# Transformer layer with gated recurrence, latent attention and convolutional feed-forward

A Trainium2 kernel in Tile, and a series of changes to it. Each change is traced through the code, then its result is given.

The kernel runs one layer over 1024 prefix positions and eight sample sequences of 16 positions, with 128 channels per partition tile. The operands of most large fp32 matmuls are split into a rounded half and a remainder, and `mm3` adds three products into a PSUM bank of tag `mm` or `bg`. Generators such as `hgrn`, `latent_q`, `rope_q` and `sample_mla` are advanced by `step` between the groups of the main loops, so their instructions stand between those of the projections and of `scores`. Tiles come from tags with fixed slots: 24 for `u`, twelve for `b`, five for `s`, seven for `w`, and four PSUM banks each for `mm` and `bg`. Data dependencies are ordered by generated semaphores, and a slot passes on after the last access to its tile.

## The inputs

The reference program's inputs, by name, type and shape:

~~~text
x_prompt: float32 [1, 1024, 1024]
x_sample: float32 [8, 16, 1024]
c_prompt: float32 [1, 1024]
c_sample: float32 [8, 1024]
cache_kv_latent: float32 [1, 8, 1024, 256]
cache_k_rope: float32 [1, 8, 1024, 64]
state_hgrn: float32 [1, 8, 4, 128, 128]
state_ffn_conv: float32 [1, 8, 2, 2816]
w_ada: float32 [1, 1024, 6144]
b_ada: float32 [1, 6144]
norm_mix_gain: float32 [1, 1024]
w_in: float32 [1, 1024, 2752]
hg_lb_logits: float32 [2, 512]
hg_norm_gain: float32 [1, 128]
mla_q_norm_gain: float32 [1, 384]
mla_kv_norm_gain: float32 [1, 256]
w_uq: float32 [1, 384, 768]
w_uk: float32 [1, 256, 4, 128]
w_uv: float32 [1, 256, 4, 128]
w_out: float32 [1, 1024, 1024]
norm_ffn_gain: float32 [1, 1024]
w_up: float32 [1, 1024, 5632]
conv_w: float32 [1, 3, 2816]
conv_b: float32 [1, 2816]
w_down: float32 [1, 2816, 1024]
final_norm_gain: float32 [1024]
~~~

## The kernel

This version passes the check below. Parts that the changes do not touch are left out, as marked.

~~~python
import math
from contextlib import ExitStack
import numpy as np
import concourse.bacc as bacc
import concourse.bass as bass
import concourse.tile as tile
from concourse import mybir
from concourse.bass_utils import run_bass_kernel_spmd
F32 = mybir.dt.float32
F32R = mybir.dt.float32r
U8 = mybir.dt.uint8
AF = mybir.ActivationFunctionType
ALU = mybir.AluOpType
AX = mybir.AxisListType
P = 128
DM = 1024
SEQ = 1024
NB = 8
DS = 16
NSMP = NB * DS
T = SEQ + NSMP
PAST = 1024
HH = 4
QL = 384
KVL = 256
ROPE = 64
DFF = 2816
NFF = DFF // P
EPS = 1e-6
SCALE = (128 + 64) ** -0.5
HSCALE = 128 ** -0.5
KT = DM // P
TG = 384
NTG = 3
NT = T // P
EXT = 2 + SEQ + NB * (DS + 2)
CV = EXT - 2
NEG = -3.0e38
SH1, SC1, G1, SH2, SC2, G2 = range(6)
ADA_BLOCKS = (
# ... lines 41 to 45 left out
V_BADA = 0
V_GMIX = 48
V_GFFN = 56
V_GFIN = 64
V_QG = 72
V_KVG = 75
V_HGG = 77
V_LB = 78
V_CW = 86
V_CB = 152
NV = 174
LEVELS = (0, 1, 2, 4, 8, 16)
# ... lines 58 to 72 left out
def _rope_tables():
    half = ROPE // 2
    inv = (10000.0 ** (-np.arange(half) / half)).astype(np.float32)
    pos = np.concatenate([np.arange(SEQ), np.tile(PAST + np.arange(DS), NB)]).astype(np.float32)
    ang = (pos[None, :] * inv[:, None]).astype(np.float32)
    cos = np.cos(ang.astype(np.float64)).astype(np.float32)
    sin = np.sin(ang.astype(np.float64)).astype(np.float32)
    return np.tile(cos, (4, 1)), np.concatenate([-sin, sin, -sin, sin], 0)
def layout(i):
# ... lines 82 to 94 left out
    w = g["w_in"][0]
    def unit(a):
        return a.reshape(a.shape[0] // P, P, a.shape[1]).transpose(1, 0, 2)
    def cols(a, o, n=P):
        return unit(a[:, o:o + n])
# ... lines 100 to 125 left out
    def ch(a):
        return a.reshape(-1, P).T
# ... lines 128 to 133 left out
    for j in range(4):
        for b in range(9):
            sel[32 * j + b, b] = 1
    bm = (np.arange(P)[:, None] // DS == np.arange(NB)[None, :]).astype(f)
    r["cst"] = c(np.concatenate([np.eye(P, dtype=f), np.ones((P, P), f), sel, bm], 1))
    r["msk"] = _masks()
    co, si = _rope_tables()
    r["rope"] = c(np.stack([co, si]))
    return r
OUTS = {
    "y": (KT, P, T),
    "lat_o": (2, P, T),
    "kpe_o": (ROPE, T),
    "sp_o": (HH, P, P),
    "ss_o": (HH, P, NB, P),
    "cv_o": (P, NFF, 9, 2),
}
def unlayout(o):
    y = o["y"].reshape(DM, T).T
    lat = o["lat_o"].reshape(KVL, T).T
    kpe = o["kpe_o"].T
    cv = o["cv_o"].transpose(2, 3, 1, 0).reshape(9, 2, DFF)
    c = np.ascontiguousarray
    return (
        c(y[:SEQ]).reshape(1, SEQ, DM),
        c(y[SEQ:]).reshape(NB, DS, DM),
        c(lat[:SEQ]).reshape(1, 1, SEQ, KVL),
        c(kpe[:SEQ]).reshape(1, 1, SEQ, ROPE),
        c(o["sp_o"]).reshape(1, 1, HH, P, P),
        c(cv[:1]).reshape(1, 1, 2, DFF),
        c(lat[SEQ:]).reshape(1, NB, DS, KVL),
        c(kpe[SEQ:]).reshape(1, NB, DS, ROPE),
        c(o["ss_o"].transpose(2, 0, 1, 3)).reshape(1, NB, HH, P, P),
        c(cv[1:]).reshape(1, NB, 2, DFF),
    )
class Layer:
    def __init__(self, tc, I, O, ctx):
        self.tc, self.nc, self.I, self.O = tc, tc.nc, I, O
        e = ctx.enter_context
        self.cp = e(tc.tile_pool(name="cp", bufs=1))
        self.wp = e(tc.tile_pool(name="wp", bufs=1))
        self.up = e(tc.tile_pool(name="up", bufs=1))
        self.pp = e(tc.tile_pool(name="pp", bufs=1, space=bass.MemoryType.PSUM))
        self.dp = e(tc.tile_pool(name="dp", bufs=1, space=bass.MemoryType.DRAM))
        self.n = 0
        self.lab = "k"
        self.bg, self.slow = [], []
    def name(self, s):
        self.n += 1
        import sys
        f = sys._getframe(2).f_code.co_name
        return f"{f}_{s}{self.n}"
    def u(self, shape=(P, T), dt=F32, s="u"):
        return self.up.tile(list(shape), dt, tag="u", bufs=24, name=self.name(s))
    def b(self, shape=(P, T), dt=F32, s="b"):
        return self.up.tile(list(shape), dt, tag="b", bufs=12, name=self.name(s))
    def s(self, shape, dt=F32):
        return self.up.tile(list(shape), dt, tag="s", bufs=5, name=self.name("s"))
    def t(self, n=1, k="t"):
        return self.up.tile([P, n], F32, tag="t", bufs=12, name=self.name(k))
    def ps(self, tag="mm"):
        return self.pp.tile([P, 512], F32, tag=tag, bufs=4, name=self.name(tag))
    def const(self, shape, dt=F32):
        return self.cp.tile(list(shape), dt, name=self.name("c"))
    def step(self, n):
        for _ in range(n):
            self.advance(self.bg)
        for _ in range(2):
            self.advance(self.slow)
    def advance(self, gens):
        for g in list(gens):
            if next(g, self) is self:
                gens.remove(g)
    def drain(self, gens=None):
        while gens or (gens is None and self.bg):
            self.advance(gens or self.bg)
    def wload(self, src, shape, eng=None):
        nc = self.nc
        raw, hi, lo = self.w(shape), self.w(shape, F32R), self.w(shape, F32R)
        nc.sync.dma_start(raw, src)
        nc.scalar.copy(hi, raw)
        (eng or nc.gpsimd).tensor_sub(lo, raw, hi.bitcast(F32))
        return hi, lo
    def w(self, shape, dt=F32):
        return self.wp.tile(list(shape), dt, tag="w", bufs=7, name=self.name("w"))
    def split(self, hi, lo, raw):
        self.nc.scalar.copy(hi, raw)
        self.nc.vector.tensor_sub(lo, raw, hi.bitcast(F32))
    def mm3(self, out, w, x, start, stop):
        mm = self.nc.tensor.matmul
        mm(out, lhsT=w[0], rhs=x[0], start=start, stop=False)
        mm(out, lhsT=w[0], rhs=x[1], start=False, stop=False)
        mm(out, lhsT=w[1], rhs=x[0], start=False, stop=stop)
    def rstd(self, r, v, l):
        nc = self.nc
        nc.scalar.activation(l, v, AF.Ln)
        nc.scalar.activation(r, l, AF.Exp, scale=-0.5)
        nc.vector.tensor_mul(l, r, r)
        nc.vector.scalar_tensor_tensor(l, v, -0.5, l, op0=ALU.mult, op1=ALU.mult)
        nc.vector.scalar_tensor_tensor(r, l, 1.5, r, op0=ALU.add, op1=ALU.mult)
    def ms(self, v, sq, n, tag="bg"):
        nc = self.nc
        w = sq.shape[-1]
        for o in range(0, w, 512):
            m = min(512, w - o)
            p = self.ps(tag)
            nc.tensor.matmul(p[:, :m], lhsT=self.ones, rhs=sq[:, o:o + m], start=True, stop=True)
            nc.vector.tensor_scalar(v[:, o:o + m], p[:, :m], 1.0 / n, EPS, op0=ALU.mult, op1=ALU.add)
    def explog(self):
        self.tc.keep_in_program_order(self.nc.scalar.preload_act_table_set("natural_log_exp_and_others"))
    def constants(self):
        nc, I = self.nc, self.I
        self.vec = self.const([P, NV])
        cst = self.const([P, 2 * P + 9 + NB])
        self.ident, self.ones = cst[:, :P], cst[:, P:2 * P]
        self.sel, self.bmask = cst[:, 2 * P:2 * P + 9], cst[:, 2 * P + 9:]
# ... lines 250 to 263 left out
        V = self.vec
# ... lines 265 to 278 left out
        nc.vector.tensor_scalar(self.omlb, self.lb, -1.0, 1.0, op0=ALU.mult, op1=ALU.add)
    def ada_load(self, b, new=None):
        w = [(new or self.u)([P, 4, 256], s="wa") for _ in range(2)]
        for i in range(2):
            self.nc.sync.dma_start(w[i], self.I["w_ada"][b, :, 4 * i:4 * i + 4])
        return w
# ... lines 285 to 309 left out
    def ada_rest(self):
        for b in range(8, 24):
            w = self.ada_load(b, self.b)
            yield
            yield from self.ada(b, w)
    def smod(self, m, i):
        return self.mod[:, m, i, 1:9].unsqueeze(2).to_broadcast([P, NB, DS])
    def modulate(self, t, kt, sc, sh, lo, hi):
        nc = self.nc
        n = min(hi, SEQ)
        if n > lo:
            nc.scalar.activation(t[:, lo:n], t[:, lo:n], AF.Identity, bias=self.mod[:, sh, kt, 0:1], scale=self.mod[:, sc, kt, 0:1])
        if hi > SEQ:
            v = t[:, SEQ:T].rearrange("p (b t) -> p b t", t=DS)
            nc.vector.tensor_mul(v, v, self.smod(sc, kt))
            nc.vector.tensor_add(v, v, self.smod(sh, kt))
    def front(self):
# ... lines 327 to 331 left out
        def load(g):
            for kt in range(KT):
                nc.sync.dma_start(xs[kt][:, cs[g]], I["x"][kt, :, cs[g]])
        def stats(g):
            for kt in range(KT):
                self.sumsq(acc[:, cs[g]], xs[kt][:, cs[g]], kt == 0, nc.vector)
            self.ms(v[:, cs[g]], acc[:, cs[g]], DM, "mm")
            self.rstd(r[:, cs[g]], v[:, cs[g]], acc[:, cs[g]])
        load(0)
        ws = [self.wload(I["w_in"][j], [P, KT, P], nc.vector) for j in range(2)]
        stats(0)
        wa = [self.ada_load(0)]
        load(1)
        wa.append(self.ada_load(1))
        load(2)
        h = [(self.u(dt=F32R, s="hh"), self.u(dt=F32R, s="hl")) for _ in range(KT)]
        banks = [self.ps("mm") for _ in range(4)] + [self.ps("bg") for _ in range(2)]
        def prep(kt, g):
            x = xs[kt]
            nc.gpsimd.tensor_mul(x[:, cs[g]], x[:, cs[g]], r[:, cs[g]])
            self.modulate(x, kt, SC1, SH1, TG * g, TG * g + TG)
            self.split(h[kt][0][:, cs[g]], h[kt][1][:, cs[g]], x[:, cs[g]])
        def mult(kt, g):
            for i in range(2):
                self.mm3(banks[3 * i + g][:, :TG], (ws[i][0][:, kt], ws[i][1][:, kt]), (h[kt][0][:, cs[g]], h[kt][1][:, cs[g]]), kt == 0, kt == KT - 1)
        for _ in self.ada(0, wa[0]):
            pass
        for kt in range(KT + 2):
            if kt < KT:
                prep(kt, 0)
            if kt + 2 < KT:
                wa.append(self.ada_load(kt + 2))
            if kt + 1 < KT:
                for _ in self.ada(kt + 1, wa[kt + 1]):
                    pass
            if kt < KT:
                mult(kt, 0)
            if kt < 2:
                stats(kt + 1)
            for g in (1, 2):
                if 0 <= kt - g < KT:
                    prep(kt - g, g)
                    mult(kt - g, g)
        self.h = h
        outs = []
        for i in range(2):
            o = self.u(s="po")
            for g in range(NTG):
                nc.scalar.copy(o[:, TG * g:TG * g + TG], banks[3 * i + g][:, :TG])
            outs.append(o)
        return outs
    def unit(self, j, scale=None, steps=3, new=None):
        nc = self.nc
        w = self.wload(self.I["w_in"][j], [P, KT, P])
        o = (new or self.u)(s="po")
        for g in range(NTG):
            c = slice(TG * g, TG * g + TG)
            p = self.ps()
            for kt in range(KT):
                hi, lo = self.h[kt]
                self.mm3(p[:, :TG], (w[0][:, kt], w[1][:, kt]), (hi[:, c], lo[:, c]), kt == 0, kt == KT - 1)
            if scale is None:
                nc.scalar.copy(o[:, c], p[:, :TG])
            else:
                nc.scalar.mul(o[:, c], p[:, :TG], scale)
            self.step(steps)
        return o
    def vpair(self, pr, steps=3):
        nc = self.nc
        ws = [self.wload(self.I["w_hi"][pr, :, 4 * i:4 * i + 4], [P, 4, 256]) for i in range(2)]
        vs = [self.u([P, NT, P], s="v") for _ in range(2)]
        for j in range(NT):
            p = self.ps()
# ... lines 405 to 409 left out
            for i in range(2):
                nc.scalar.copy(vs[i][:, j], p[:, P * i:P * i + P])
            if j % 3 == 2:
                self.step(steps)
        return vs
    def hgrn(self, hd, hf, hg, hq, v):
        nc, I = self.nc, self.I
        s0 = self.b([P, NB, P], s="s0")
        nc.sync.dma_start(s0, I["st_h"][hd])
        f, gate = self.b(s="f"), self.b(s="gate")
        nc.scalar.activation(f, hf, AF.Sigmoid)
# ... lines 421 to 431 left out
        A = self.s([P, NT, 32])
        AF_ = self.b([P, NT, P], s="AF")
        nc.gpsimd.memset(AF_, 0.0)
        for li, h in enumerate(LEVELS + (32,)):
# ... lines 436 to 438 left out
            else:
                X = self.b(s="X")
                def vw(a, i):
                    return a[:, :ns].rearrange("p (n two h) -> p n two h", two=2, h=h)[:, :, i]
                if h == 1:
                    nc.gpsimd.tensor_copy(vw(X, 0), vw(k, 0))
# ... lines 445 to 480 left out
        X = self.b([P, 8, 2, 64], s="X")
        def half(a, i):
            return a[:, :SEQ].rearrange("p (j c t) -> p j c t", c=2, t=64)[:, :, i]
# ... lines 484 to 509 left out
        S = self.b([P, 8, P], s="S")
# ... lines 511 to 534 left out
        for o in range(0, NT, 4):
            m = min(4, NT - o)
            pb = self.ps("bg")
            for j in range(o, o + m):
# ... lines 539 to 542 left out
                elif j == 8:
                    for b in range(NB):
# ... lines 545 to 547 left out
                        )
            nc.scalar.copy(ot[:, P * o:P * (o + m)], pb[:, :P * m])
            nc.scalar.activation(sq[:, P * o:P * (o + m)], pb[:, :P * m], AF.Square)
            yield
# ... lines 552 to 559 left out
    def phase_b(self):
        self.mix = [self.dp.tile([P, T], F32, name=self.name("mix")) for _ in range(8)]
        first = self.front()
        vs = [None] * HH
        for hd in range(HH):
            if hd == 0:
                hf, hg = first
            else:
                hf, hg = self.unit(3 * hd), self.unit(3 * hd + 1)
            hq = self.unit(3 * hd + 2, HSCALE)
            if hd % 2 == 0:
                vs[hd], vs[hd + 1] = self.vpair(hd // 2)
            self.drain()
            self.bg.append(self.hgrn(hd, hf, hg, hq, vs[hd]))
            if hd == 0:
                self.slow.append(self.ada_rest())
    def normed(self, tiles, g, n):
        nc, V = self.nc, self.vec
        acc, sq = self.b(s="acc"), self.b(s="sq")
        nc.scalar.activation(acc, tiles[0], AF.Square)
        for t in tiles[1:]:
            nc.scalar.activation(sq, t, AF.Square)
            nc.vector.tensor_add(acc, acc, sq)
        yield
        v, r = self.b(s="v"), sq
        self.ms(v, acc, n)
        yield
        self.rstd(r, v, acc)
        yield
        for i, t in enumerate(tiles):
            nc.vector.scalar_tensor_tensor(t, t, V[:, g + i:g + i + 1], r, op0=ALU.mult, op1=ALU.mult)
    def rope(self, t):
        nc = self.nc
        q = self.b(s="rq")
        for i in range(4):
            d, e = 32 * i, 32 * (i ^ 1)
            nc.sync.dma_start(q[d:d + 32], t[e:e + 32])
        yield
        nc.gpsimd.tensor_mul(t, t, self.cos)
        nc.vector.tensor_mul(q, q, self.sin)
        nc.vector.tensor_add(t, t, q)
        yield
    def latent_q(self, cq):
        yield from self.normed(cq, V_QG, QL)
        for t in cq:
            hi, lo = self.u(dt=F32R, s="cqh"), self.u(dt=F32R, s="cql")
            self.split(hi, lo, t)
            self.cqs.append((hi, lo))
            yield
    def latent_kv(self, lat):
        nc = self.nc
        yield from self.normed(lat, V_KVG, KVL)
        for j, t in enumerate(lat):
            nc.scalar.dma_start(self.O["lat_o"][j], t)
            hi, lo = self.b([P, SEQ], F32R, s="lh"), self.b([P, SEQ], F32R, s="ll")
            self.split(hi, lo, t[:, :SEQ])
            nc.gpsimd.tensor_copy(self.lat_s[:, j], t[:, SEQ:])
            self.lats.append((hi, lo))
            yield
    def rope_k(self, kp):
        nc = self.nc
        yield from self.rope(kp)
        nc.scalar.dma_start(self.O["kpe_o"], kp[:ROPE])
        self.kph, self.kpl = self.b([P, SEQ], F32R, s="kh"), self.b([P, SEQ], F32R, s="kl")
        self.split(self.kph, self.kpl, kp[:, :SEQ])
        nc.gpsimd.tensor_copy(self.kp_s, kp[:, SEQ:])
        yield
    def rope_q(self, h, rr):
        nc = self.nc
        yield from self.rope(rr)
        a, b = self.u([P, SEQ], F32R, s="qs"), self.u([P, SEQ], F32R, s="qs")
        nc.scalar.copy(a[:64], rr[:64, :SEQ])
        nc.vector.tensor_sub(a[64:], rr[:64, :SEQ], a[:64].bitcast(F32))
        nc.scalar.copy(b[64:], rr[64:, :SEQ])
        nc.vector.tensor_sub(b[:64], rr[64:, :SEQ], b[64:].bitcast(F32))
        self.qs[h], self.qs[h + 1] = a, b
        for j in range(2):
            src = rr[64 * j:64 * j + 64, SEQ:].rearrange("p (b t) -> p b t", t=DS)
            for d in range(2):
                nc.vector.tensor_copy(self.qp_s[64 * d:64 * d + 64, :, h + j], src)
        yield
    def mla_in(self):
        nc, I, V = self.nc, self.I, self.vec
        cq = [self.unit(12 + j, steps=4) for j in range(3)]
        kp = self.unit(17, steps=4)
        self.drain()
        self.smp = self.b([P, 7, P], s="smp")
        self.lat_s, self.kp_s, self.qn_s = self.smp[:, :2], self.smp[:, 2], self.smp[:, 3:]
        self.cqs, self.lats = [], []
        self.cos, self.sin = self.b(s="cos"), self.b(s="sin")
        nc.sync.dma_start(self.cos, I["rope"][0])
        nc.sync.dma_start(self.sin, I["rope"][1])
        self.bg.append(self.latent_q(cq))
        lat = [self.unit(15, steps=2, new=self.b)]
        self.drain()
        self.bg.append(self.rope_k(kp))
        lat.append(self.unit(16, steps=2, new=self.b))
        self.drain()
        self.bg.append(self.latent_kv(lat))
        self.q, self.qs = [None] * HH, [None] * HH
        self.qp_s = self.b([P, NB, HH, DS], s="qps")
        order = (4, 0, 1, 5, 2, 3)
        wq = {}
        for n, u in enumerate(order):
            if n % 2 == 0:
                pr = order[n:n + 2]
                raw, hi, lo = self.w([P, 2, 3, P]), self.w([P, 2, 3, P], F32R), self.w([P, 2, 3, P], F32R)
                for i, j in enumerate(pr):
                    nc.sync.dma_start(raw[:, i], I["w_uq"][:, j])
                self.split(hi, lo, raw)
                for i, j in enumerate(pr):
                    wq[j] = (hi[:, i], lo[:, i])
            w = wq[u]
            if u < 4:
                hi, lo = self.u([P, SEQ], F32R, s="qh"), self.u([P, SEQ], F32R, s="ql")
                self.q[u] = (hi, lo)
            else:
                raw = self.u(s="qr")
            for g in range(NTG):
                c = slice(TG * g, TG * g + TG)
                p = self.ps()
                for k in range(3):
                    self.mm3(p[:, :TG], (w[0][:, k], w[1][:, k]), (self.cqs[k][0][:, c], self.cqs[k][1][:, c]), k == 0, k == 2)
                if u >= 4:
                    nc.scalar.copy(raw[:, c], p[:, :TG])
                else:
                    m = min(TG, SEQ - TG * g)
                    c = slice(TG * g, TG * g + m)
                    nc.scalar.copy(hi[:, c], p[:, :m])
                    nc.vector.tensor_sub(lo[:, c], p[:, :m], hi[:, c].bitcast(F32))
                    if m < TG:
                        nc.scalar.copy(self.qn_s[:, u], p[:, m:TG])
                self.step(1)
            if u >= 4:
                self.bg.append(self.rope_q(2 * (u - 4), raw))
        self.drain()
    def keys(self, pr):
        nc = self.nc
        K = []
        for h in (2 * pr, 2 * pr + 1):
            hi, lo = self.u([P, SEQ], F32R, s="Kh"), self.u([P, SEQ], F32R, s="Kl")
            for o in (0, 512):
                p = self.ps()
                for c in range(2):
                    w = [a[:, c, P * h:P * h + P] for a in self.wuk]
                    self.mm3(p, w, [a[:, o:o + 512] for a in self.lats[c]], c == 0, c == 1)
                nc.scalar.copy(hi[:, o:o + 512], p)
                nc.vector.tensor_sub(lo[:, o:o + 512], p, hi[:, o:o + 512].bitcast(F32))
            K.append((hi, lo))
        V = []
        for q in range(2):
            hi, lo = self.u([P, 4, 256], F32R, s="Vh"), self.u([P, 4, 256], F32R, s="Vl")
            for j in range(4):
                p = self.ps()
                o = 512 * q + P * j
                for c in range(2):
                    w = [a[:, c, 256 * pr:256 * pr + 256] for a in self.wuv]
                    self.mm3(p[:, :256], [a[:, o:o + P] for a in self.lats[c]], w, c == 0, c == 1)
                nc.scalar.copy(hi[:, j], p[:, :256])
                nc.vector.tensor_sub(lo[:, j], p[:, :256], hi[:, j].bitcast(F32))
            V.append((hi, lo))
        return K, V
# ... lines 722 to 742 left out
    def scores(self, h, pj, K):
        nc, mm = self.nc, self.nc.tensor.matmul
        qh, ql = self.q[h]
        qs = self.qs[h]
        r0 = 64 * (h % 2)
        Ps = []
        for i in (2 * pj, 2 * pj + 1):
            n = P * (i + 1)
            c = slice(P * i, P * i + P)
            nch = -(-n // 512)
            w = n // nch
            pt = self.w([P, SEQ])
            pieces = []
            for b in range(nch):
                p = self.ps()[:, :w]
                k = slice(w * b, w * b + w)
                mm(p, lhsT=qh[:, c], rhs=K[0][:, k], start=True, stop=False)
                mm(p, lhsT=qh[:, c], rhs=K[1][:, k], start=False, stop=False)
                mm(p, lhsT=ql[:, c], rhs=K[0][:, k], start=False, stop=False)
                mm(p, lhsT=qs[:, c], rhs=self.kph[:, k], start=False, stop=False)
                mm(p, lhsT=qs[r0:r0 + 64, c], rhs=self.kpl[r0:r0 + 64, k], start=False, stop=True)
                pieces.append((p, pt[:, k]))
            nc.vector.memset(pieces[-1][0][:64, w - 64:], NEG)
            l = self.softmax(pieces)
            nc.vector.tensor_scalar_mul(pt[:, :n], pt[:, :n], l)
            Ps.append(pt)
        return Ps
    def values(self, h, pj, Ps, V):
        nc = self.nc
        po = self.ps("bg")
        nk = 2 * pj + 2
        Ts = []
        for k in range(0, nk, 2):
            pb = self.ps("bg")
            last = k == nk - 2
            w = 384 if last else 512
            nc.tensor.transpose(pb[:, 0:128], Ps[0][:, P * k:P * k + P], self.ident)
            nc.tensor.transpose(pb[:, 128:256], Ps[1][:, P * k:P * k + P], self.ident)
            if not last:
                nc.tensor.transpose(pb[:, 256:384], Ps[0][:, P * k + P:P * k + 256], self.ident)
            nc.tensor.transpose(pb[:, w - 128:w], Ps[1][:, P * k + P:P * k + 256], self.ident)
            t = self.b([P, 2, 512], F32R, s="T")
            nc.scalar.copy(t[:, 0, :w], pb[:, :w])
            nc.vector.tensor_sub(t[:, 1, :w], pb[:, :w], t[:, 0, :w].bitcast(F32))
            Ts.append(t)
        for k in range(nk):
            vv = [a[:, k % 4, P * (h % 2):P * (h % 2) + P] for a in V[k // 4]]
            t = Ts[k // 2]
            if k == nk - 1:
                self.mm3(po[:, 128:256], vv, (t[:, 0, 256:384], t[:, 1, 256:384]), False, True)
            else:
                c = slice(256 * (k % 2), 256 * (k % 2) + 256)
                self.mm3(po[:, :256], vv, (t[:, 0, c], t[:, 1, c]), k == 0, False)
        o = self.s([P, 256])
        nc.scalar.copy(o, po[:, :256])
        nc.scalar.dma_start(self.mix[4 + h][:, 256 * pj:256 * pj + 256], o)
    def sample_mla(self):
        nc, I, mm = self.nc, self.I, self.nc.tensor.matmul
        wk = self.b([P, HH, KVL], s="wkT")
        nc.sync.dma_start(wk, I["w_ukT"])
        ql = self.b([P, 2, NB, HH, DS], s="qlat")
        for c in range(2):
            p = self.ps("bg")
            for h in range(HH):
                mm(p[:, P * h:P * h + P], lhsT=wk[:, h, P * c:P * c + P], rhs=self.qn_s[:, h], start=True, stop=True)
            for h in range(HH):
                nc.scalar.copy(ql[:, c, :, h], p[:, P * h:P * h + P].rearrange("p (b t) -> p b t", t=DS))
        ln = self.s([P, KVL])
        p = self.ps("bg")
        for c in range(2):
            nc.tensor.transpose(p[:, P * c:P * c + P], self.lat_s[:, c], self.ident)
        nc.scalar.copy(ln, p[:, :KVL])
        yield
        for pr in range(NB // 2):
            bs = (2 * pr, 2 * pr + 1)
            lT, ln_ = [], []
            kp = self.u([P, PAST], s="kp")
            nc.sync.dma_start(kp, I["kpeT"][pr])
            for b in bs:
                a = [self.u([P, PAST], s="lT") for _ in range(2)]
                for c in range(2):
                    nc.sync.dma_start(a[c], I["latT"][b, :, c])
                lT.append(a)
            for b in bs:
                a = [self.u([P, 4, KVL], s="ln") for _ in range(2)]
                for c in range(2):
                    nc.sync.dma_start(a[c], I["lat"][b, :, 4 * c:4 * c + 4])
                ln_.append(a)
            pt = self.b([P, T], s="Ps")
            nc.gpsimd.memset(pt[:, PAST:], 0.0)
            def score(d, o, w):
                for j, b in enumerate(bs):
                    r = slice(64 * j, 64 * j + 64)
                    if o < PAST:
                        sl = slice(o, o + w)
                        k = [lT[j][c][:, sl] for c in range(2)] + [kp[r, sl]]
                    else:
                        sl = slice(DS * b, DS * b + DS)
                        k = [self.lat_s[:, c, sl] for c in range(2)] + [self.kp_s[r, sl]]
                    for c in range(2):
                        mm(d[r, :w], lhsT=ql[:, c, b], rhs=k[c], start=c == 0, stop=False, tile_position=(0, 64 * j))
                    mm(d[r, :w], lhsT=self.qp_s[r, b], rhs=k[2], start=False, stop=True, tile_position=(64 * j, 64 * j))
            new = self.s([P, DS])
            pb = self.ps("bg")
            score(pb, PAST, DS)
            nc.scalar.copy(new, pb[:, :DS])
            ps = []
            for o in (0, 512):
                ps.append(self.ps("bg"))
                score(ps[-1], o, 512)
                yield
            mx = [self.t() for _ in range(3)]
            for o, a in enumerate((ps[0], ps[1], new)):
                nc.vector.tensor_reduce(mx[o], a, axis=AX.X, op=ALU.max)
            nc.vector.tensor_max(mx[0], mx[0], mx[1])
# ... lines 858 to 860 left out
            for o in range(2):
                nc.scalar.activation(pt[:, 512 * o:512 * o + 512], ps[o], AF.Exp, bias=mx[0], accum_out=ls[o])
            for j, b in enumerate(bs):
                r = slice(64 * j, 64 * j + 64)
                nc.scalar.activation(pt[r, PAST + DS * b:PAST + DS * b + DS], new[r], AF.Exp, bias=mx[0][r], accum_out=ls[2][r])
            nc.vector.tensor_add(ls[0], ls[0], ls[1])
            nc.vector.tensor_add(ls[0], ls[0], ls[2])
            nc.vector.reciprocal(ls[0], ls[0])
            nc.vector.tensor_scalar_mul(pt, pt, ls[0])
            yield
            PT = self.u([P, NT, P], s="PT")
            for o in range(0, NT, 4):
                m = min(4, NT - o)
                pb = self.ps("bg")
                for j in range(m):
                    nc.tensor.transpose(pb[:, P * j:P * j + P], pt[:, P * (o + j):P * (o + j) + P], self.ident)
                nc.scalar.copy(PT[:, o:o + m], pb[:, :P * m].rearrange("p (j t) -> p j t", t=P))
            yield
            po = self.ps("bg")
            for k in range(NT):
                for j in range(2):
                    rhs = ln if k == 8 else ln_[j][k // 4][:, k % 4]
                    mm(po[64 * j:64 * j + 64, :KVL], lhsT=PT[:, k, 64 * j:64 * j + 64], rhs=rhs, start=k == 0, stop=k == NT - 1, tile_position=(0, 64 * j))
            ol = self.s([P, KVL])
            nc.scalar.copy(ol, po[:, :KVL])
            yield
            pb = self.ps("bg")
            for c in range(2):
                nc.tensor.transpose(pb[:, P * c:P * c + P], ol[:, P * c:P * c + P], self.ident)
            for j, b in enumerate(bs):
                for c in range(2):
                    nc.scalar.copy(ql[:, c, b], pb[:, P * c + 64 * j:P * c + 64 * j + 64].rearrange("p (h t) -> p h t", t=DS))
            yield
        wv = self.u([P, 2, 512], s="wv")
        nc.sync.dma_start(wv, I["w_uv"])
        pb = self.ps("bg")
        for h in range(HH):
            for c in range(2):
                mm(pb[:, P * h:P * h + P], lhsT=wv[:, c, P * h:P * h + P], rhs=ql[:, c, :, h], start=c == 0, stop=c == 1)
        os_ = self.u([P, HH, P], s="os")
        nc.scalar.copy(os_, pb.rearrange("p (h t) -> p h t", t=P))
        for h in range(HH):
            nc.scalar.dma_start(self.mix[4 + h][:, SEQ:], os_[:, h])
        yield
    def phase_c(self):
        nc = self.nc
        self.mla_in()
        self.wuk, self.wuv = [], []
        for a, n in ((self.wuk, "w_uk"), (self.wuv, "w_uv")):
            raw, hi, lo = self.w([P, 2, 512]), self.u([P, 2, 512], F32R), self.u([P, 2, 512], F32R)
            nc.sync.dma_start(raw, self.I[n])
            self.split(hi, lo, raw)
            a += [hi, lo]
        pend = None
        for pr in range(2):
            K, V = self.keys(pr)
            if pr == 1:
                self.bg.append(self.sample_mla())
            for i in range(2):
                h = 2 * pr + i
                for pj in range(4):
                    Ps = self.scores(h, pj, K[i])
                    if pend:
                        self.values(*pend)
                    pend = (h, pj, Ps, V)
                    self.step(1)
        self.values(*pend)
    def mixed(self, g):
        nc = self.nc
        ms = []
        for k in range(0, KT, 3):
            n = min(3, KT - k)
            raw, hi, lo = self.u([P, 3, TG], s="mr"), self.u([P, 3, TG], F32R, s="mh"), self.u([P, 3, TG], F32R, s="ml")
            for i in range(n):
                nc.sync.dma_start(raw[:, i], self.mix[k + i][:, TG * g:TG * g + TG])
            self.split(hi[:, :n], lo[:, :n], raw[:, :n])
            ms += [(hi[:, i], lo[:, i]) for i in range(n)]
        return ms
    def proj_out(self, g, ms):
        nc = self.nc
        c = slice(TG * g, TG * g + TG)
        acc = self.s([P, TG])
        for d in range(KT):
            w = self.wload(self.I["w_out"][d], [P, KT, P])
            p = self.ps()
            for k in range(KT):
                self.mm3(p[:, :TG], (w[0][:, k], w[1][:, k]), ms[k], k == 0, k == KT - 1)
            self.residual(self.x2[d], p, d, g, G1)
            self.sumsq(acc, self.x2[d][:, c], d == 0)
            self.step(1)
        return acc
    def sumsq(self, acc, x, first, eng=None):
        nc = self.nc
        eng = eng or nc.gpsimd
        if first:
            nc.scalar.activation(acc, x, AF.Square)
        else:
            sq = self.s([P, TG])
            nc.scalar.activation(sq, x, AF.Square)
            eng.tensor_add(acc, acc, sq)
    def norm2(self, g, acc):
        nc = self.nc
        c = slice(TG * g, TG * g + TG)
        r, v = self.s([P, TG]), self.s([P, TG])
        self.ms(v, acc, DM)
        self.rstd(r, v, acc)
        for d in range(KT):
            t = self.u([P, T], s="t")
            nc.vector.tensor_mul(t[:, c], self.x2[d][:, c], r)
            self.modulate(t, d, SC2, SH2, TG * g, TG * g + TG)
            self.split(self.h2[d][0][:, c], self.h2[d][1][:, c], t[:, c])
    def phase_d(self):
        nc, I = self.nc, self.I
        self.x2 = [self.b(s="x2") for _ in range(KT)]
        for d in range(KT):
            nc.sync.dma_start(self.x2[d], I["x"][d])
        accs = [self.proj_out(g, self.mixed(g)) for g in range(2)]
        self.drain()
        ms = self.mixed(2)
        self.h2 = [(self.u(dt=F32R, s="h2h"), self.u(dt=F32R, s="h2l")) for _ in range(KT)]
        for g in range(2):
            self.norm2(g, accs[g])
        self.norm2(2, self.proj_out(2, ms))
    def residual(self, x2, p, d, g, m):
        nc = self.nc
        lo = TG * g
        hi = min(lo + TG, SEQ)
        nc.vector.scalar_tensor_tensor(x2[:, lo:hi], p[:, :hi - lo], self.mod[:, m, d, 0:1], x2[:, lo:hi], op0=ALU.mult, op1=ALU.add)
        if hi - lo < TG:
            t = self.s([P, P])
            nc.vector.tensor_mul(t.rearrange("p (b t) -> p b t", t=DS), p[:, hi - lo:TG].rearrange("p (b t) -> p b t", t=DS), self.smod(m, d))
            nc.vector.tensor_add(x2[:, SEQ:], x2[:, SEQ:], t)
    def ffn(self):
        nc, I, V = self.nc, self.I, self.vec
        sin, sout = self.s([P, NFF, NB, 2]), self.s([P, NFF, 9, 2])
        nc.sync.dma_start(sin, I["st_c"])
        GR = 2
        for q in range(0, NFF, GR):
            gs = []
            ext, cv, wa, wv, gt, pv = {}, {}, {}, {}, {}, {}
            def up_a(j, gg):
                if j not in ext:
# ... lines 1003 to 1013 left out
            def conv(j):
                e = ext[j]
                nc.gpsimd.tensor_copy(sout[:, j, :8], e[:, SEQ:SEQ + 18 * 8].rearrange("p (n c) -> p n c", c=18)[:, :, :2])
                nc.gpsimd.tensor_copy(sout[:, j, 8], e[:, EXT - 2:])
                c = cv[j] = self.b([P, EXT], s="cv")
                w = [V[:, V_CW + NFF * i + j:V_CW + NFF * i + j + 1] for i in range(3)]
                nc.vector.tensor_scalar(c[:, :CV], e[:, :CV], w[0], V[:, V_CB + j:V_CB + j + 1], op0=ALU.mult, op1=ALU.add)
                for i in (1, 2):
                    nc.vector.scalar_tensor_tensor(c[:, :CV], e[:, i:i + CV], w[i], c[:, :CV], op0=ALU.mult, op1=ALU.add)
                nc.scalar.activation(c[:, :CV], c[:, :CV], AF.Gelu)
            def up_v(j, gg):
                if j not in wv:
                    wv[j] = self.wload(I["w_up"][j, 1], [P, KT, P])
                for g in gg:
                    pv[j, g] = self.ps()
                    self.gemm(pv[j, g], wv[j], g)
# ... lines 1030 to 1077 left out
    def seqs(self, a, o):
        return a[:, SEQ + o:SEQ + o + NB * (DS + 2)].rearrange("p (b t) -> p b t", t=DS + 2)
    def gemm(self, p, w, g):
        c = slice(TG * g, TG * g + TG)
        for k in range(KT):
            self.mm3(p[:, :TG], (w[0][:, k], w[1][:, k]), [a[:, c] for a in self.h2[k]], k == 0, k == KT - 1)
# ... lines 1084 to 1098 left out
def body(tc, I, O):
    with ExitStack() as ctx:
        L = Layer(tc, I, O, ctx)
        L.constants()
        L.phase_b()
        L.phase_c()
        L.phase_d()
        L.ffn()
def kernel(**inputs):
    arrays = layout(inputs)
    nc = bacc.Bacc("TRN2", target_bir_lowering=False, num_devices=1)
    I = {k: nc.dram_tensor(f"in_{k}", a.shape, mybir.dt.from_np(a.dtype), kind="ExternalInput").ap() for k, a in arrays.items()}
    O = {k: nc.dram_tensor(f"out_{k}", list(s), F32, kind="ExternalOutput").ap() for k, s in OUTS.items()}
    with tile.TileContext(nc) as tc:
        body(tc, I, O)
    r = run_bass_kernel_spmd(nc, [{f"in_{k}": a for k, a in arrays.items()}], core_ids=[0])
    return unlayout({k: r.results[0][f"out_{k}"] for k in OUTS})
~~~

## The check

Each version is built for the chip and then run in the instruction-level simulator with its race detector on. The run must end, and the outputs must be finite and agree with the reference within bounds. A version can fail by a data race (a PSUM bank conflict among them), a semaphore race, a deadlock, NaN or inf, wrong values, a read of memory that it has not written, or a refusal by the build. The simulator fills memory that was never written with NaN and refuses most reads of bytes that still belong to an earlier tile. Tile gives a tile its slot at its first write; tiles of one tag take their slots in the order in which the code first writes them, while other ready work may be reordered; a deadlock over slots is found when the kernel is built.

## Change 1, to the kernel above

~~~diff
--- before.py
+++ after.py
@@ -380,10 +380,10 @@
                 nc.scalar.copy(o[:, TG * g:TG * g + TG], banks[3 * i + g][:, :TG])
             outs.append(o)
         return outs
-    def unit(self, j, scale=None, steps=3, new=None):
+    def unit(self, j, scale=None, steps=3):
         nc = self.nc
         w = self.wload(self.I["w_in"][j], [P, KT, P])
-        o = (new or self.u)(s="po")
+        o = self.u(s="po")
         for g in range(NTG):
             c = slice(TG * g, TG * g + TG)
             p = self.ps()
@@ -602,7 +602,7 @@
     def latent_q(self, cq):
         yield from self.normed(cq, V_QG, QL)
         for t in cq:
-            hi, lo = self.u(dt=F32R, s="cqh"), self.u(dt=F32R, s="cql")
+            hi, lo = self.b(dt=F32R, s="cqh"), self.b(dt=F32R, s="cql")
             self.split(hi, lo, t)
             self.cqs.append((hi, lo))
             yield
@@ -650,10 +650,10 @@
         nc.sync.dma_start(self.cos, I["rope"][0])
         nc.sync.dma_start(self.sin, I["rope"][1])
         self.bg.append(self.latent_q(cq))
-        lat = [self.unit(15, steps=2, new=self.b)]
+        lat = [self.unit(15, steps=2)]
         self.drain()
         self.bg.append(self.rope_k(kp))
-        lat.append(self.unit(16, steps=2, new=self.b))
+        lat.append(self.unit(16, steps=2))
         self.drain()
         self.bg.append(self.latent_kv(lat))
         self.q, self.qs = [None] * HH, [None] * HH
@@ -812,6 +812,7 @@
         for c in range(2):
             nc.tensor.transpose(p[:, P * c:P * c + P], self.lat_s[:, c], self.ident)
         nc.scalar.copy(ln, p[:, :KVL])
+        olT = self.b([P, 2, HH, P], s="olT")
         yield
         for pr in range(NB // 2):
             bs = (2 * pr, 2 * pr + 1)
@@ -889,14 +890,14 @@
                 nc.tensor.transpose(pb[:, P * c:P * c + P], ol[:, P * c:P * c + P], self.ident)
             for j, b in enumerate(bs):
                 for c in range(2):
-                    nc.scalar.copy(ql[:, c, b], pb[:, P * c + 64 * j:P * c + 64 * j + 64].rearrange("p (h t) -> p h t", t=DS))
+                    nc.scalar.copy(olT[:, c, :, DS * b:DS * b + DS], pb[:, P * c + 64 * j:P * c + 64 * j + 64].rearrange("p (h t) -> p h t", t=DS))
             yield
         wv = self.u([P, 2, 512], s="wv")
         nc.sync.dma_start(wv, I["w_uv"])
         pb = self.ps("bg")
         for h in range(HH):
             for c in range(2):
-                mm(pb[:, P * h:P * h + P], lhsT=wv[:, c, P * h:P * h + P], rhs=ql[:, c, :, h], start=c == 0, stop=c == 1)
+                mm(pb[:, P * h:P * h + P], lhsT=wv[:, c, P * h:P * h + P], rhs=olT[:, c, h], start=c == 0, stop=c == 1)
         os_ = self.u([P, HH, P], s="os")
         nc.scalar.copy(os_, pb.rearrange("p (h t) -> p h t", t=P))
         for h in range(HH):
~~~

The `cqs` halves move from tag `u` to tag `b`, the `lat` tiles move from `b` to `u`, and `sample_mla` collects its outputs in a new `b` tile, `olT`. Two things are to be checked: whether the twelve `b` slots let `latent_kv` and `rope_q` advance while `cqs` is live, and whether `olT`, `ql`, `smp`, `qp_s` and each later `pt` find `b` slots beside the eight `x2` tiles.

`cos`, `sin` and the six `cqs` halves hold eight `b` slots. `rope_k` adds `kph`, `kpl` and, through `kp_s`, `smp`: eleven. In `latent_kv`, `normed` puts `acc` in the twelfth, and `sq` finds none. `acc` stays, since `nc.vector.tensor_add(acc, acc, sq)` needs `sq`; `smp`, `kph` and `kpl` have later readers in `scores` and `sample_mla`.

`cos` and `sin` wait for `rope_q`, but its `q = self.b(s="rq")` follows `sq` in the order of tag `b`. So its `a` and `b` are not written, and in tag `u` the `hi` of `u` = 1 comes after them. That unit's three groups keep three `mm` banks. `raw` of `u` = 5 comes later still, so its first group keeps the fourth, and its second group has no bank. The remaining groups still have to read `cqs`, so no `cqs` slot goes free and the circle closes.

The second place is short too: eight `x2` with `olT`, `ql`, `smp` and `qp_s` are twelve, with none for `pt`. `mla_in` precedes `phase_d`, so its circle is met first.

Verdict: it deadlocks.

Result: the version deadlocked.

~~~text
DeadlockException: Deadlock detected!
Tile normed_sq554_4672 (needed by I-4674, InstActivation from kernel.py::581) is waiting for a slot of tag 'b' of pool 'up' (bufs=12); all of that tag's slots are held by latent_q_cqh530_4514, latent_q_cqh533_4544, latent_q_cqh535_4548, latent_q_cql531_4515, latent_q_cql534_4545, latent_q_cql536_4549, mla_in_cos516_4426, mla_in_sin517_4427, mla_in_smp515_4425, normed_acc553_4671, rope_k_kh544_4620, rope_k_kl545_4621.
Tile mla_in_mm583_4842 (needed by I-4843, InstMatmult from kernel.py::224) is waiting for a slot of tag 'mm' of pool 'pp' (bufs=4); all of that tag's slots are held by mla_in_mm578_4793, mla_in_mm579_4805, mla_in_mm580_4817, mla_in_mm582_4831.
If the tiles on a line above must be live at the same time, raise bufs= for their tag or give some of them another tag.
[cut]
~~~

## Change 2, to the kernel above

~~~diff
--- before.py
+++ after.py
@@ -923,7 +923,7 @@
                     if pend:
                         self.values(*pend)
                     pend = (h, pj, Ps, V)
-                    self.step(1)
+                    self.step(2)
         self.values(*pend)
     def mixed(self, g):
         nc = self.nc
@@ -941,7 +941,7 @@
         c = slice(TG * g, TG * g + TG)
         acc = self.s([P, TG])
         for d in range(KT):
-            w = self.wload(self.I["w_out"][d], [P, KT, P])
+            w = self.wload(self.I["w_out"][d], [P, KT, P], nc.vector)
             p = self.ps()
             for k in range(KT):
                 self.mm3(p[:, :TG], (w[0][:, k], w[1][:, k]), ms[k], k == 0, k == KT - 1)
~~~

The head loop of `phase_c` calls `self.step(2)` in place of `self.step(1)`, and `proj_out` has VectorE compute the low half of its weights in `wload`. Two things are to be checked: whether the `bg` banks and the `u`, `b` and `s` slots suffice for `sample_mla` and `values` in the new interleaving, and whether `lo` in `proj_out` is complete before `mm3` reads it.

Eight `self.step(2)` calls advance `sample_mla` sixteen times. Even if a pair keeps `ps[0]` and `ps[1]` across a `values` call, that call adds only `po` and one `pb` at a time: four `bg` banks. In tag `b`, `smp`, `qp_s`, `kph`, `kpl`, `wk`, `ql` and `pt` are seven, and `values` writes at most four `T`. In tag `u`, fourteen tiles of `q`, `qs`, `K` and `V` with `kp`, four `lT`, four `ln_` and `PT` are 24.

In `phase_d`, eight `x2` stand beside `smp`, `qp_s`, `ql` and one `pt`: twelve. The next `pt` takes the slot that the transposes of the one before set free. In tag `s`, two `acc`, one `sq`, `ln`, and `new` or `ol` are five.

`wload` ends in `(eng or nc.gpsimd).tensor_sub(lo, raw, hi.bitcast(F32))`. Both inputs are SBUF tiles from partition 0, the same start quadrant that the Trainium skill asks for in "VectorE: DVE Perf Modes". `mm3` reads `lo` as `lhsT=w[1]`, so the generated semaphore holds that matmul until VectorE has finished.

Verdict: it passes the check.

Result: the version passed the check.

## Change 3, to the kernel above

~~~diff
--- before.py
+++ after.py
@@ -650,10 +650,10 @@
         nc.sync.dma_start(self.cos, I["rope"][0])
         nc.sync.dma_start(self.sin, I["rope"][1])
         self.bg.append(self.latent_q(cq))
-        lat = [self.unit(15, steps=2, new=self.b)]
+        lat = [self.unit(15, steps=2)]
         self.drain()
         self.bg.append(self.rope_k(kp))
-        lat.append(self.unit(16, steps=2, new=self.b))
+        lat.append(self.unit(16, steps=2))
         self.drain()
         self.bg.append(self.latent_kv(lat))
         self.q, self.qs = [None] * HH, [None] * HH
~~~

The two `lat` tiles that `unit` returns in `mla_in` now come from tag `u` in place of tag `b`. Two things are to be checked: whether the 24 `u` slots let `latent_q` finish its splits while `h`, `cq`, `kp` and `lat` hold slots, and whether the `wq` loop and `rope_q` get their `u` tiles while `latent_kv` still reads `lat`.

Before `unit(15, steps=2)` stores its result, tag `u` holds sixteen `h` halves, three `cq` and `kp`: 20. The first `lat` makes 21. Each split in `latent_q` writes two `cqs` halves and is the last reader of its `cq`, so the count goes 23, 22, 24, 23. The third `hi` is the 24th, and the third `lo` waits.

The second `lat` comes after that `lo` in tag order, but the matmuls of `unit(16, steps=2)` need no `u` slot. Their three groups fit in three of the four `mm` banks, and they are the last readers of `h`. When they end, sixteen slots go free, the `lo` is written, and the second `lat` empties the banks.

After that, `kp`, two `lat` and six `cqs` halves hold nine slots. The `wq` loop writes eight `q` halves and two `raw`, and `rope_q` writes four `qs`: fourteen more. All 23 fit in 24 together, so neither the loop nor `rope_q` has to wait for `latent_kv` to give up `lat`.

Verdict: it passes the check.

Result: the version passed the check.

## Change 4, to the kernel above

~~~diff
--- before.py
+++ after.py
@@ -812,6 +812,7 @@
         for c in range(2):
             nc.tensor.transpose(p[:, P * c:P * c + P], self.lat_s[:, c], self.ident)
         nc.scalar.copy(ln, p[:, :KVL])
+        olT = self.b([P, 2, HH, P], s="olT")
         yield
         for pr in range(NB // 2):
             bs = (2 * pr, 2 * pr + 1)
@@ -889,7 +890,7 @@
                 nc.tensor.transpose(pb[:, P * c:P * c + P], ol[:, P * c:P * c + P], self.ident)
             for j, b in enumerate(bs):
                 for c in range(2):
-                    nc.scalar.copy(ql[:, c, b], pb[:, P * c + 64 * j:P * c + 64 * j + 64].rearrange("p (h t) -> p h t", t=DS))
+                    nc.scalar.copy(olT[:, c, :, DS * b:DS * b + DS], pb[:, P * c + 64 * j:P * c + 64 * j + 64].rearrange("p (h t) -> p h t", t=DS))
             yield
         wv = self.u([P, 2, 512], s="wv")
         nc.sync.dma_start(wv, I["w_uv"])
~~~

In `sample_mla`, a new `b` tile `olT` receives the transposed output of each pair, which was formerly copied back into `ql`. Two things are to be checked: whether the `rhs` of the final matmuls with `wv` holds the attention outputs of all pairs, and whether the twelve `b` slots serve `olT`, `ql`, `smp`, `qp_s` and each later `pt` beside the eight `x2` tiles of `phase_d`.

The final `mm` still has `rhs=ql[:, c, :, h]`, while the copy that brought each pair's output into `ql` now writes `olT`. `ql` therefore keeps the projected queries and `olT` has no reader, so the sample outputs would be wrong. That fault needs a run; the slots are settled earlier, when the kernel is built.

`phase_c` advances `sample_mla` eight times. One advance reaches the first `yield` and each pair has six printed ones, so pairs 2 and 3 begin in `proj_out`, after the eight `x2` loads. By then `smp`, `qp_s`, `ql` and `olT` hold the other four `b` slots: twelve. `nc.gpsimd.memset(pt[:, PAST:], 0.0)` of pair 2 asks for a thirteenth.

`smp`, `qp_s` and `ql` are read by `score` in pairs 2 and 3, and `olT` is written by both. Every `x2` is still to be updated by `self.proj_out(2, ms)`. Its `ms` reads the `mix` columns from `SEQ` on, which `sample_mla` stores after pair 3. Pair 2 waits for slots that only its own progress releases.

Verdict: it deadlocks.

Result: the version deadlocked.

~~~text
DeadlockException: Deadlock detected!
Tile sample_mla_Ps1052_6998 (needed by I-6999, InstMemset from kernel.py::833) is waiting for a slot of tag 'b' of pool 'up' (bufs=12); all of that tag's slots are held by mla_in_qps547_4651, mla_in_smp515_4425, phase_d_x2982_6661, phase_d_x2983_6662, phase_d_x2984_6663, phase_d_x2985_6664, phase_d_x2986_6665, phase_d_x2987_6666, phase_d_x2988_6667, phase_d_x2989_6668, sample_mla_olT805_5907, sample_mla_qlat800_5883.
Tile wload_w1225_7836 (needed by I-7839, InstTensorCopy from kernel.py::214) is waiting for a slot of tag 'w' of pool 'wp' (bufs=7); all of that tag's slots are held by wload_w1208_7724, wload_w1209_7725, wload_w1213_7760, wload_w1214_7761, wload_w1219_7798, wload_w1220_7799, wload_w1224_7835.
[cut]
~~~
